# A change to a kernel

A Trainium2 kernel in raw Bass. Each change is traced through the code before it is run; then its result is given, and at the end why.

## The inputs

From the reference program:

~~~python
D_MODEL = 2048
BATCH = 1
SEQ = 256
DEPTH = 1
MEM_LEN = 256
MIX_W = D_MODEL
LRU_W = MIX_W // 4
LRU_BLOCKS = 4
LRU_CONV = 4
LRU_C = 8.0
ML_W = 3 * MIX_W // 8
ML_HEADS = 4
ML_DH = ML_W // ML_HEADS
ML_QKV_BLOCK = 4
ML_CONV = 4
ML_CHUNK = 128
MO_W = MIX_W - LRU_W - ML_W
MO_HEADS = 6
MO_DH = MO_W // MO_HEADS
MOBA_BLOCK = 256
MOBA_TOPK = 3
MOBA_Q_CHUNK = 16
XA_HEADS = 4
XA_DH = 128
XA_W = XA_HEADS * XA_DH
RMS_EPS = 1e-6
LN_EPS = 1e-5
NEG_INF = -1e30
SPLIT_SIZES = (LRU_W, LRU_W, ML_W, ML_W, ML_W, ML_HEADS, ML_HEADS, MO_W, MO_W, MO_W, MO_W)
IN_COLS = sum(SPLIT_SIZES)
SPLIT_POINTS = tuple(int(v) for v in np.cumsum(SPLIT_SIZES)[:-1])
DEPTH_2 = 2
GRID_W = 64
CTX_LEN = 256
N_MIXERS = 2
N_POOL_LAYERS = (DEPTH_2 + N_MIXERS - 1) // N_MIXERS
N_MLA_LAYERS = DEPTH_2 // N_MIXERS
POOL_WIDTH = D_MODEL
POOL_GROUPS = 4
POOL_GROUP_DIM = POOL_WIDTH // POOL_GROUPS
POOL_WINDOWS = (2, 4, 8, 16)
MLA_HEADS = 16
Q_LORA_RANK = 512
KV_LORA_RANK = 512
Q_BLOCK = 128
def setup_inputs(seed=0):
    out = dict(first_inputs(seed))
    for name, value in second_inputs(seed + 1).items():
        if name != "x":
            out[name + "_2"] = value
    return out
def setup_inputs(seed=0):
    import zlib
    import numpy as np
    out = dict(_drawn_inputs(seed))
    spreads = {}
    factors = {'mix_norm_g': 2.87,
     'lru_ba': 8.0,
     'lru_bx': 8.0,
     'ml_conv_b': 5.031,
     'ml_bi': 64.0,
     'ml_norm_g': 7.864,
     'xa_norm_g': 8.0,
     'mem_norm_g': 8.0,
     'ada_b_2': 3.274,
     'pool_b_grp_2': 8.0,
     'mla_q_norm_2': 3.429}
    for name, (base, spread) in spreads.items():
        noise = np.random.default_rng([zlib.crc32(name.encode()), seed]).standard_normal(out[name].shape)
        drawn = base * np.exp(spread * noise) if base else spread * noise
        out[name] = jnp.asarray(drawn.astype(out[name].dtype))
    for name, factor in factors.items():
        out[name] = (out[name] * factor).astype(out[name].dtype)
    return out
~~~

## The kernel

This version passes the check below. Parts that the changes do not touch are left out, as marked.

~~~python
from contextlib import ExitStack
import numpy as np
import concourse.bass as bass
from concourse import mybir
F32 = mybir.dt.float32
F32R = mybir.dt.float32r
ACT = mybir.ActivationFunctionType
ALU = mybir.AluOpType
AX = mybir.AxisListType
P = 128
T = 256
D = 2048
KD = D // P
GW = 512
# ... lines 15 to 40 left out
def plan(steps):
# ... lines 42 to 45 left out
    for p in steps:
        p.chunk0, p.tile0 = chunk, tile
        p.freed = "act" if p.kind in ("copy1", "copy2", "grp", "gain1", "gain2") else "dve"
        p.free0 = count[p.freed]
# ... lines 50 to 87 left out
    of = {
        "mem_g": a["mem_norm_g"][0], "mix_g": a["mix_norm_g"][0], "c": a["c_2"][0], "c_ctx": a["c_ctx_2"],
        "lru_conv_w": a["lru_conv_w"][0], "xa_g": a["xa_norm_g"][0], "final_g": a["final_norm_g"],
        "pre0": a["pre_norm_2"][0], "ada_b0": a["ada_b_2"][0], "ada_b1": a["ada_b_2"][1], "pre1": a["pre_norm_2"][1],
        "post0": a["post_norm_2"][0], "post1": a["post_norm_2"][1], "pool_b": a["pool_b_grp_2"][0],
        "pool_s": a["pool_scale_2"][0], "ml_conv_w": a["ml_conv_w"][0], "ml_conv_b": a["ml_conv_b"][0],
# ... lines 94 to 103 left out
LX, LZ, U, O, Z, G = 40, 44, 48, 54, 60, 66
# ... lines 105 to 116 left out
    def inc(self, ins, *key):
        self.done += 1
        assert self.order[key] == self.done, (key, self.order[key], self.done)
        ins.then_inc(self.sem, 1)
        if self.chain:
            self.chain.wait_ge(self.sem, self.done)
    def wait(self, eng, *key):
        eng.wait_ge(self.sem, self.order[key])
def build(nc, a, out):
# ... lines 126 to 131 left out
    win_b = Product("win_b", w_in, 4, 1, 3, 1, "root1", dest=LX + 24, col0=6 * GW)
    win_c = Product("win_c", w_in, 4, 6, 4, 1, "root1", dest=MIXED, col0=3336, banks=4)
    mixa = Product("mixa", w_out, 2, 4, 4, 1, "add1", half=1, dest=0, korder=[0, 1], banks=2)
    mixo = Product("mixo", w_out, 2, 4, 4, 1, "add1", half=1, dest=0, korder=[2, 3], banks=2)
    xq = Product("xq", wq, 4, 1, 4, 1, "root1", dest=40, banks=5)
    xo = Product("xo", wo, 1, 4, 4, 1, "add1", src="ps", dest=0, banks=6)
# ... lines 138 to 153 left out
    mo = Product("mo", mw_out, 4, 4, 2, 1, "token", width=GW, banks=4)
    pool_chain = [pu[3], pu[2], pg[3], pu[1], pg[2], pu[0], pg[1], pgate[3], pg[0], pgate[2], pgate[1], pgate[0], po]
    products = [kv, win_a, win_b, win_c, mixa, mixo, xq, xo] + pool_chain + [cq, mg01, mg2, ckv, kr, mg3]
    for j in range(8):
        products += [uq[j], ukv[j]]
    products += [mo]
# ... lines 160 to 163 left out
    SPARSE = {win_c: {divmod(c, 4): 2 for c in range(1, 24, 2)},
              mixa: {key: 2 for key in ((0, 0), (0, 1), (1, 1), (2, 0), (2, 1), (3, 1))},
              mixo: {(i, 1): 2 for i in range(4)},
              xq: {(0, 1): 2, (0, 3): 2}, xo: {(1, 0): 2, (3, 0): 2}}
# ... lines 168 to 179 left out
    with ctx:
# ... lines 181 to 189 left out
        BIG = sb("big", [P, NB, T])
# ... lines 191 to 208 left out
        ident = sb("ident", [P, P])
# ... lines 210 to 216 left out
        PB = [ctx.enter_context(nc.psum_tensor(f"bank{i}", [P, 512], F32)) for i in range(8)]
        raw_ready = [[sem(f"raw_ready{n}{h}") for h in range(2)] for n in range(2)]
        hi_ready, lo_ready, chunk_done, tile_done = sem("hi_ready"), sem("lo_ready"), sem("chunk_done"), sem("tile_done")
        dve_freed, act_freed = sem("bank_freed_dve"), sem("bank_freed_act")
# ... lines 221 to 226 left out
        freed = {"dve": dve_freed, "act": act_freed}
        ident_in, blocks_in, mask_in, vec_in = [sem(n + "_in") for n in ("ident", "blockmask", "mlmask", "vectors")]
# ... lines 229 to 278 left out
        def act_high(act, p, i, j):
            c = p.chunk0 + p.chunks * i + j
            slot = c % 2
            for h in range(2):
# ... lines 283 to 286 left out
                for view in packed(p):
                    ins = nc.scalar.activation(view(HI[:, slot, ks, :], False), view(RAW[:, slot, ks, :], True), ACT.Copy)
# ... lines 289 to 324 left out
        def act_evac(act, p, i, only=None):
            for n in range(p.tiles) if only is None else [only]:
                if p.kind == "copy1":
                    wait_tile(act, p, i, n)
                    nc.scalar.activation(dest_ap(p, i, n), PB[p.bank[i, n]][:, 0:T], ACT.Copy).then_inc(act_freed, 1)
                elif p.kind == "copy2":
# ... lines 331 to 338 left out
                    nc.scalar.activation(d, src, ACT.Copy).then_inc(act_freed, 1)
# ... lines 340 to 346 left out
                elif p.kind == "gain2":
# ... lines 348 to 351 left out
                    for q in range(2):
                        nc.scalar.activation(d[:, q * T:(q + 1) * T], bank[:, q * T:(q + 1) * T], ACT.Copy,
# ... lines 354 to 367 left out
        def dve_evac(dve, p, i, only=None):
            for n in range(p.tiles) if only is None else [only]:
                d = dest_ap(p, i, n)
                if p.kind == "sum1":
                    wait_tile(dve, p, i, n)
                    both = PB[p.bank[i, n]][:, :].rearrange("p (s t) -> p t s", s=2)
                    nc.vector.tensor_reduce(d, both, AX.X, ALU.add).then_inc(dve_freed, 1)
                if p.kind == "gate1":
                    dve.wait_ge(gate_ready, p.gate0 + p.tiles * i + n + 1)
                    nc.vector.tensor_tensor(d, d, PB[p.bank[i, n]][:, 0:T], ALU.mult).then_inc(dve_freed, 1)
                elif p.kind == "add1":
                    wait_tile(dve, p, i, n | 1 if p.banks == 2 else n)
                    nc.vector.tensor_tensor(d, own_half(p, PB[p.bank[i, n]], n), d, ALU.add).then_inc(dve_freed, 1)
                elif p.kind == "root1":
                    wait_tile(dve, p, i, n)
                    nc.vector.tensor_tensor(d, PB[p.bank[i, n]][:, 0:T], RM if p is kv else RST[:, :], ALU.mult).then_inc(dve_freed, 1)
                elif p.kind == "latent1":
# ... lines 385 to 387 left out
                    nc.vector.tensor_tensor(d, bank[:, 0:T], RX, ALU.mult).then_inc(dve_freed, 1)
                elif p.kind == "gate2":
                    dve.wait_ge(gate_ready, p.gate0 + n + 1)
                    nc.vector.tensor_tensor(GT(p, n), GT(p, n), PB[p.bank[i, n]][:, :], ALU.mult).then_inc(dve_freed, 1)
                    dve.wait_ge(dve_freed, p.free0 + n + 1)
# ... lines 393 to 416 left out
        def dve_strip_columns(dve):
# ... lines 418 to 423 left out
            nc.vector.tensor_tensor(SUM4[:, :], ident[:, 0:24], ident[:, 32:56], ALU.add).then_inc(strip_columns, 1)
            for n in range(2):
                dve.wait_ge(strip_columns, 4 + n)
                nc.vector.tensor_tensor(SUM4[:, :], SUM4[:, :], ident[:, 64 + 32 * n:88 + 32 * n], ALU.add).then_inc(strip_columns, 1)
# ... lines 428 to 460 left out
        def act_rows(act, turn):
# ... lines 462 to 465 left out
            nc.scalar.activation(ROWS[turn][0:rows_, :], PB[4][0:rows_, :], ACT.Copy).then_inc(rows_moved, 1)
# ... lines 467 to 591 left out
        PRIMED = {"front": [win_c], "cross": [xo]}
# ... lines 593 to 595 left out
        def prime(eng, name, split):
            for p in PRIMED.get(name, []):
                split(eng, p, 0, 0)
# ... lines 599 to 638 left out
        def row_diagonal(diag, sums, h):
            return nc.vector.tensor_scalar(diag[:, h * P:(h + 1) * P], ident[:, :], sums[:, h:h + 1], None, ALU.mult)
# ... lines 641 to 647 left out
        def act_norm_high(act, n, first=0, last=None):
            for k in range(first, n["nk"] if last is None else last):
                act.wait_ge(hf_ready, n["hf0"] + k + 1)
                if n["shift"] is None:
                    nc.scalar.activation(n["dst"](k, 0), hf_tile(n, k), ACT.Copy).then_inc(xh_ready, 1)
# ... lines 653 to 712 left out
        def pe_front(pe):
# ... lines 714 to 736 left out
            pe_product(pe, win_b)
        def act_front(act):
            s = nc.scalar.activation
            act.dma_start(PV[:, :], a["vectors"]).then_inc(vec_in, 16)
            act.dma_start(ident[:, :], a["ident"]).then_inc(ident_in, 16)
# ... lines 742 to 746 left out
            def channels_high(half, t0, gain, q, loaded, name):
                act.wait_ge(loaded[q], 16)
                for k in range(4):
                    ins = s(operand_of(half, q, 0)[:, k, :], tile(t0 + 4 * q + k), ACT.Copy,
# ... lines 751 to 791 left out
            act_product(act, win_b, last=False)
            act_high(act, win_c, 0, 0)
        def dve_front(dve):
# ... lines 795 to 853 left out
            dve_product(dve, win_b, former=win_a)
            dve_low(dve, win_c, 0, 0)
            dve_evac(dve, win_b, 0)
            dve_strip_columns(dve)
        def sp_front(sp):
# ... lines 859 to 872 left out
            sp_product(sp, win_b)
# ... lines 874 to 912 left out
        lru_tap = steps("lru_tap_act", [("c3", b) for b in range(4)])
# ... lines 914 to 989 left out
        order = [("ml", 6), ("lru", 4), ("mo", 6), ("xo", 4), ("pp3", 4), ("pp2", 4), ("pp1", 4), ("pp0", 4), ("py3", 4), ("py2", 4), ("py1", 4), ("py0", 4)]
# ... lines 991 to 994 left out
        def act_split(act, name, k, src, dst):
            nc.scalar.activation(dst, src, ACT.Copy).then_inc(split_hi, 1)
# ... lines 997 to 1010 left out
        fg_in, sel_in, lw_in = sem("forget_rows_in"), sem("sel_in"), sem("lru_w_in")
# ... lines 1012 to 1067 left out
        def pe_mgates(pe):
# ... lines 1069 to 1071 left out
            for q in range(6):
                ins = pe.transpose(PB[7][:, 4 * q:4 * q + 4], QR(q), ident[0:4, 0:4])
# ... lines 1074 to 1099 left out
        def act_projected(act, i):
            s = nc.scalar.activation
            mp_pe.wait(act, "q", i)
            mp_act.inc(s(QTT(i), PB[5][:, 0:T], ACT.Copy), "q", i)
            mp_pe.wait(act, "k", i)
            mp_act.inc(s(tile(KT + i), PB[6][:, 0:T], ACT.Copy, scale=DH ** -0.5), "k", i)
            mp_act.inc(s(KTV[:, i * P:(i + 1) * P], PB[6][:, T:T + P], ACT.Copy, scale=DH ** -0.5), "kt", i)
            mp_pe.wait(act, "v", i)
            mp_act.inc(s(VTV[:, :, i * P:(i + 1) * P], PB[7][:, 0:T].rearrange("p (c f) -> p c f", c=2), ACT.Copy), "v", i)
# ... lines 1109 to 1113 left out
        def act_gate_copy(act, i):
            og_pe.wait(act, "o", i | 1)
            og_so.inc(nc.scalar.activation(SOV[:, :, i * P:(i + 1) * P], gate_bank(i).rearrange("p (c f) -> p c f", c=2),
                                           ACT.Copy), "so", i)
# ... lines 1118 to 1130 left out
        def pe_out_gate(pe, i):
# ... lines 1132 to 1134 left out
            for c in range(2):
                ins = pe.transpose(gate_bank(i)[:, c * P:(c + 1) * P], tile(O + i)[:, c * P:(c + 1) * P], ident[:, :])
# ... lines 1137 to 1212 left out
        def act_states(act, h):
            mh_pe.wait(act, "cs", h)
            for n, (t, r0, r1, off) in enumerate(segs(h)):
                ins = nc.scalar.activation(CS[r0:r1, t, :], PB[CS_BANK[h]][r0:r1, 256 * n:256 * n + 193], ACT.Copy)
# ... lines 1217 to 1253 left out
            v, st = nc.vector, mh_norm
            h, c = units[u]
            hn = HNV[:, c, DH * h:DH * (h + 1)]
            mh_act.wait(dve, "std", u)
            st.inc(v.reciprocal(MV_(u)[:, 1:2], MV_(u)[:, 1:2]), "rs", u)
            st.wait(dve, "rs", u)
            st.inc(v.tensor_scalar(hn, hn, MV_(u)[:, 0:1], MV_(u)[:, 1:2], ALU.subtract, ALU.mult), "hn", u)
        mf_act = steps("mf_act", [("z", i) for i in range(6)])
        mf_dve = steps("mf_dve", [("z", i) for i in range(6)] + [("y", i) for i in range(6)])
        mf_pe = steps("mf_pe", [("t", i) for i in range(6)])
        def finish_bank(i):
            return PB[5 + i // 2][:, (i % 2) * T:(i % 2 + 1) * T]
        def dve_finish(dve, i):
            mf_pe.wait(dve, "t", i | 1)
            mf_dve.inc(nc.vector.scalar_tensor_tensor(tile(Z + i), finish_bank(i), V["ml_g"][:, i:i + 1], tile(Z + i),
                                                      ALU.mult, ALU.mult), "y", i)
        def pe_finish(pe, i):
            mh_norm.wait(pe, "hn", 7)
            for c in range(2):
                ins = pe.transpose(finish_bank(i)[:, c * P:(c + 1) * P], HNV[:, c, i * P:(i + 1) * P], ident[:, :])
            mf_pe.inc(ins, "t", i)
        def pe_beside(pe, c):
            if c == 1:
                pe.wait_ge(lw_in, 32)
                pe_lru(pe, 0)
                pe_lru(pe, 1)
            elif c == 2:
                pe_lru(pe, 2)
                pe_lru(pe, 3)
                pe_out_gate(pe, 0)
                pe_out_gate(pe, 1)
            elif c == 3:
                for i in range(2, 6):
                    pe_out_gate(pe, i)
            elif 5 <= c <= 10:
                pe_project(pe, c - 5)
            elif c == 11:
                pe_mgates(pe)
            elif c == 12:
                for h in range(3):
                    pe_states(pe, h)
            elif c == 13:
                pe_states(pe, 3)
                pe_scores(pe, 0)
                pe_scores(pe, 1)
            elif 14 <= c <= 17:
                u = 2 * (c - 14)
                pe_values(pe, u)
                pe_values(pe, u + 1)
                if u < 6:
                    pe_scores(pe, u + 2)
                    pe_scores(pe, u + 3)
            elif c == 19:
                for i in range(6):
                    pe_finish(pe, i)
        def act_beside(act, c):
            s = nc.scalar.activation
            if c == 0:
                for b in range(4):
                    act_lru_tap(act, b)
                act.dma_start(rF, BIG[4:8, G, :]).then_inc(fg_in, 16)
                lru_act.inc(s(sp4, V["lru_lambda"], ACT.Abs), "abs")
                lru_act.inc(s(sp4, sp4, ACT.Exp, scale=-1.0), "exp")
                for i in range(3):
                    act_out_gate(act, i)
                act_ml_tap(act, 0)
            elif c == 1:
                for i in range(1, 6):
                    act_ml_tap(act, i)
                act_high(act, win_c, 0, 2)
                for i in range(3, 6):
                    act_out_gate(act, i)
                mg_dve.wait(act, "f")
                mg_act.inc(s(rY, rF, ACT.Abs), "abs")
                mg_act.inc(s(rY, rY, ACT.Exp, scale=-1.0), "exp")
            elif c in (2, 3):
                act_lru_gates(act, 2 * c - 4)
                act_lru_gates(act, 2 * c - 3)
            elif c == 4:
                for i in range(6):
                    act_gate_copy(act, i)
                for i in range(5):
                    act_silu(act, i)
            elif c == 5:
                act_silu(act, 5)
            elif 6 <= c <= 11:
                act_projected(act, c - 6)
                if c == 8:
                    for i in range(6):
                        mf_act.inc(s(tile(O + i), tile(Z + i), ACT.Sigmoid), "z", i)
                if c == 10:
                    act_rates(act)
                if c == 11:
                    act_lru_decay(act)
            elif c == 13:
                for h in range(4):
                    act_weights(act, h)
                for h in range(3):
                    act_states(act, h)
            elif c == 14:
                act_states(act, 3)
            elif c == 15:
                for b in range(4):
                    lru_dve.wait(act, "q2", b)
                    lru_act.inc(s(lq(b), lq(b), ACT.Sqrt), "sq", b)
            elif 16 <= c <= 19:
                act_spread(act, 2 * c - 32)
                if c == 18:
                    act_high(act, win_c, 4, 3)
                act_spread(act, 2 * c - 31)
            elif c == 22:
                lru_dve.wait(act, "y", 3)
                for i in range(6):
                    mf_dve.wait(act, "y", i)
                    act_split(act, "ml", i, tile(Z + i), XS[:, 4 + i, 0, T:2 * T])
                act.dma_start(DIST, a["dist"].rearrange("(q p) k -> p q k", p=P)).then_inc(dist_in, 16)
# ... lines 1370 to 1465 left out
        def act_middle(act):
# ... lines 1467 to 1476 left out
            act_high(act, mixo, 0, 0)
            act_moba(act, 8)
        def dve_middle(dve):
# ... lines 1480 to 1496 left out
            dve_low(dve, mixo, 0, 0)
# ... lines 1498 to 1525 left out
        def pe_cross_values(pe, n):
            if n:
                cr_act.wait(pe, "v", n - 1)
            for m in range(4):
                ins = pe.transpose(PB[7][:, m * P:(m + 1) * P], cr_v(2 * n + m // 2)[:, (m % 2) * P:(m % 2 + 1) * P], ident[:, :])
            cr_pe.inc(ins, "v", n)
        def act_cross_values(act, n):
            cr_pe.wait(act, "v", n)
            cr_act.inc(nc.scalar.activation(cr_two(n), PB[7][:, :], ACT.Copy), "v", n)
        def pe_cross(pe):
            def turn(h):
                cr_dve.wait(pe, "nr", h, 1)
                if h >= 2:
                    cr_act.wait(pe, "pt", h - 2)
                for kt in range(2):
                    for qt in range(2):
                        ins = pe.transpose(cr_turned(h)[:, kt * T + qt * P:kt * T + (qt + 1) * P],
                                           CL(h)[:, qt, kt * P:(kt + 1) * P], ident[:, :])
                cr_pe.inc(ins, "t", h)
            def output(h):
                cr_act.wait(pe, "pt", h)
                if h >= 2:
                    pe.wait_ge(split_lo, splits["xo"] + h - 1)
                for kt in range(2):
                    ins = pe.matmul(cr_out(h)[:, 0:T], cr_v(h)[:, kt * P:(kt + 1) * P], CP(h)[:, kt, :],
                                    start=kt == 0, stop=kt == 1)
                cr_pe.inc(ins, "o", h)
            for h in range(HEADS):
                pe.wait_ge(dve_freed, xq.free0 + h + 1)
                for qt in range(2):
                    ins = pe.matmul(cr_scores(h)[:, qt * T:(qt + 1) * T], cr_q(h)[:, qt * P:(qt + 1) * P], cr_k(h),
                                    start=True, stop=True, skip_group_check=True)
                cr_pe.inc(ins, "s", h)
            cr_act.wait(pe, "v", 1)
            turn(0)
            for h in range(HEADS):
                if h + 1 < HEADS:
                    turn(h + 1)
                output(h)
        def act_cross(act):
            s = nc.scalar.activation
            def exponentials(h):
                m = cr_stat(h)
                cr_dve.wait(act, "nm", h)
                if h >= 2:
                    cr_pe.wait(act, "t", h - 2)
                for qt in range(2):
                    cr_act.inc(s(CL(h)[:, qt, :], cr_scores(h)[:, qt * T:(qt + 1) * T], ACT.Exp, bias=m[:, qt:qt + 1], scale=scale_o,
                                 accum_out=m[:, 2 + qt:3 + qt]), "e", h, qt)
            def turned(h):
                cr_pe.wait(act, "t", h)
                if h >= 2:
                    cr_pe.wait(act, "o", h - 2)
                cr_act.inc(s(CP(h).rearrange("p a t -> p (a t)"), cr_turned(h)[:, :], ACT.Copy), "pt", h)
            def high(h):
                cr_pe.wait(act, "o", h)
                act_split(act, "xo", h, cr_out(h)[:, 0:T], cr_operand(h, 0))
            s(small[:, 63:64], EPS, ACT.Exp).then_inc(exp_table, 1)
            prime(act, "cross", act_high)
            exponentials(0)
            exponentials(1)
# ... lines 1587 to 1594 stand in the diff
            high(2)
            high(3)
        def dve_cross(dve):
            v, st = nc.vector, cr_dve
            def maxima(h):
                m = cr_stat(h)
                cr_pe.wait(dve, "s", h)
                st.inc(v.tensor_reduce(m[:, 0:2], cr_scores(h)[:, :].rearrange("p (q t) -> p q t", q=2), AX.X, ALU.max), "mx", h)
                st.inc(v.tensor_scalar(m[:, 0:2], m[:, 0:2], -scale_o, None, ALU.mult), "nm", h)
            def probs(h):
                m = cr_stat(h)
                cr_act.wait(dve, "e", h, 1)
                st.inc(v.reciprocal(m[:, 2:4], m[:, 2:4]), "rs", h)
                for qt in range(2):
                    st.inc(v.tensor_scalar(CL(h)[:, qt, :], CL(h)[:, qt, :], m[:, 2 + qt:3 + qt], None, ALU.mult), "nr", h, qt)
            def low(h):
# ... lines 1611 to 1625 stand in the diff
        mb_zz = steps("moba_z_dve", [("z", h) for h in range(6)])
        mb_pe = steps("moba_pe", [("v", 0), ("v", 1), ("s", 0), ("v", 2), ("s", 1), ("t", 0), ("s", 2), ("t", 1), ("o", 0),
                                  ("s", 3), ("t", 2), ("o", 1), ("s", 4), ("t", 3), ("o", 2), ("s", 5), ("t", 4), ("o", 3),
                                  ("t", 5), ("o", 4), ("o", 5)])
        mb_act = steps("moba_act", [("v", 0), ("v", 1), ("e", 0, 0), ("e", 0, 1), ("v", 2), ("pt", 0)]
                       + [x for h in range(1, 6) for x in (("e", h, 0), ("e", h, 1), ("pt", h))])
        mb_dve = steps("moba_dve", [x for h in range(6) for x in
                                    [("l", h), ("mx", h), ("nm", h)] + ([("o", h - 2)] if h >= 2 else [])
                                    + [("rs", h), ("nr", h, 0), ("nr", h, 1)]] + [("o", 4), ("o", 5)])
        ML = lambda h: BIG[:, 40 + 2 * (h % 2):42 + 2 * (h % 2), :]
        MP = lambda h: BIG[:, 44 + 2 * (h % 2):46 + 2 * (h % 2), :]
        mb_stat = lambda h: AST[:, 4 * (h % 2):4 * (h % 2) + 4]
        mo_operand = lambda h, part: XS[:, 10 + h, part, T:2 * T]
        def pe_moba(pe, c):
            def turn_values(n):
                if n == 2:
                    mb_act.wait(pe, "v", 1)
                for m in range(4):
                    ins = pe.transpose(PB[(6, 7, 7)[n]][:, m * P:(m + 1) * P],
                                       tile(MV[2 * n + m // 2])[:, (m % 2) * P:(m % 2 + 1) * P], ident[:, :])
                mb_pe.inc(ins, "v", n)
            def scores(h):
                if h:
                    mb_dve.wait(pe, "l", h - 1)
                for qt in range(2):
                    ins = pe.matmul(PB[5][:, qt * T:(qt + 1) * T], tile(MQ[h])[:, qt * P:(qt + 1) * P], tile(MK[h]),
                                    start=True, stop=True)
                mb_pe.inc(ins, "s", h)
            def turn_probs(h):
                mb_dve.wait(pe, "nr", h, 1)
                if h:
                    mb_act.wait(pe, "pt", h - 1)
                else:
                    mb_act.wait(pe, "v", 0)
                for kt in range(2):
                    for qt in range(2):
                        ins = pe.transpose(PB[6][:, kt * T + qt * P:kt * T + (qt + 1) * P],
                                           ML(h)[:, qt, kt * P:(kt + 1) * P], ident[:, :])
                mb_pe.inc(ins, "t", h)
            def output(h):
                mb_act.wait(pe, "pt", h)
                if h:
                    mb_dve.wait(pe, "o", h - 1)
                else:
                    mb_act.wait(pe, "v", 2)
                for kt in range(2):
                    ins = pe.matmul(PB[7][:, 0:T], tile(MV[h])[:, kt * P:(kt + 1) * P], MP(h)[:, kt, :],
                                    start=kt == 0, stop=kt == 1)
                mb_pe.inc(ins, "o", h)
            if c == 0:
                pe.wait_ge(dve_freed, win_c.free0 + 24)
                mf_dve.wait(pe, "y", 5)
                turn_values(0)
                turn_values(1)
                scores(0)
# ... lines 1681 to 1693 left out
        def act_moba(act, c):
            s = nc.scalar.activation
            def values(n):
                mb_pe.wait(act, "v", n)
                mb_act.inc(s(BIG[:, MV[2 * n]:MV[2 * n] + 2, :].rearrange("p a t -> p (a t)"), PB[(6, 7, 7)[n]][:, :], ACT.Copy),
                           "v", n)
            def exponentials(h):
                mb_dve.wait(act, "nm", h)
                if h >= 2:
                    mb_pe.wait(act, "t", h - 2)
                for qt in range(2):
                    mb_act.inc(s(ML(h)[:, qt, :], ML(h)[:, qt, :], ACT.Exp, bias=mb_stat(h)[:, qt:qt + 1], scale=scale_o,
                                 accum_out=mb_stat(h)[:, 2 + qt:3 + qt]), "e", h, qt)
            def probs(h):
                mb_pe.wait(act, "t", h)
                if h >= 2:
                    mb_pe.wait(act, "o", h - 2)
                mb_act.inc(s(MP(h).rearrange("p a t -> p (a t)"), PB[6][:, :], ACT.Copy), "pt", h)
            if c == 0:
                act.wait_ge(dve_freed, win_c.free0 + 24)
                for h in range(6):
                    mb_z.inc(s(tile(O + h), tile(MZ[h]), ACT.Sigmoid), "z", h)
            elif c == 1:
                values(0)
                values(1)
                exponentials(0)
            elif c == 2:
                values(2)
                probs(0)
                exponentials(1)
            elif c < 7:
                probs(c - 2)
                exponentials(c - 1)
            elif c == 7:
                probs(5)
                for h in range(4):
                    mb_dve.wait(act, "o", h)
                    act_split(act, "mo", h, tile(MZ[h]), mo_operand(h, 0))
            else:
                for h in (4, 5):
                    mb_dve.wait(act, "o", h)
                    act_split(act, "mo", h, tile(MZ[h]), mo_operand(h, 0))
        def dve_moba(dve, c):
# ... lines 1737 to 1745 left out
            def probs(h):
                mb_act.wait(dve, "e", h, 1)
                st.inc(v.reciprocal(mb_stat(h)[:, 2:4], mb_stat(h)[:, 2:4]), "rs", h)
                for qt in range(2):
                    st.inc(v.tensor_scalar(ML(h)[:, qt, :], ML(h)[:, qt, :], mb_stat(h)[:, 2 + qt:3 + qt], None, ALU.mult),
                           "nr", h, qt)
# ... lines 1752 to 1759 left out
            elif c < 7:
# ... lines 1761 to 1765 left out
                probs(c - 1)
            elif c == 7:
                output(4)
            else:
                for h in range(4):
                    dve_split(dve, "mo", h, tile(MZ[h]), mo_operand(h, 1), mo_operand(h, 0))
                output(5)
                for h in (4, 5):
                    dve_split(dve, "mo", h, tile(MZ[h]), mo_operand(h, 1), mo_operand(h, 0))
# ... lines 1775 to 1817 left out
        def pe_mixo(pe):
# ... lines 1819 to 1821 left out
            for c in range(8):
                i, j = divmod(c, 2)
                if c < 2:
                    pe.wait_ge(split_lo, splits["mo"] + (2, 6)[c])
                pe_chunk(pe, mixo, i, j, slab_after(mixo, i, j))
# ... lines 1827 to 1840 left out
        def act_mixo(act):
            s = nc.scalar.activation
            def operand(i):
                for n in range(4):
                    k = 4 * i + n
                    act.wait_ge(dve_freed, mixo.free0 + k + 1)
                    mix_act.inc(s(XS[:, k, 0, 0:T], tile(k), ACT.Copy, scale=V["xa_g"][:, k:k + 1]), "h", k)
# ... lines 1848 to 1850 left out
            act.wait_ge(split_lo, splits["mo"] + 6)
# ... lines 1852 to 1855 left out
            for c in range(8):
                i, j = divmod(c, 2)
                if c:
                    act_high(act, mixo, i, j)
# ... lines 1860 to 1868 left out
            for j in range(4):
# ... lines 1870 to 1872 left out
                if j == 1:
                    act.wait_ge(chunk_done, 2 * (mixo.chunk0 + 8))
# ... lines 1875 to 1883 left out
        def dve_mixo(dve):
# ... lines 1885 to 1893 left out
            for c in range(8):
                i, j = divmod(c, 2)
                if c:
                    dve_low(dve, mixo, i, j)
                if i and j == 0:
                    dve_evac(dve, mixo, i - 1)
                if i and j == 1:
                    operand(i - 1)
                dve_ada(dve, mixo, i, j)
            for j in range(4):
                dve_low(dve, xq, 0, j)
                if j == 0:
# ... lines 1906 to 1910 left out
                    dve_evac(dve, mixo, 3)
# ... lines 1912 to 1930 left out
        def pe_xo(pe):
# ... lines 1932 to 1934 left out
            pe.wait_ge(split_lo, splits["xo"] + 4)
            for i in range(4):
                pe_chunk(pe, xo, i, 0, slab_after(xo, i, 0))
# ... lines 1938 to 1951 left out
        def act_xo(act):
            def squares(i):
                for n in range(4):
                    k = 4 * i + n
                    act.wait_ge(dve_freed, xo.free0 + k + 1)
# ... lines 1957 to 1960 left out
            for i in range(4):
                if unprimed(xo, i, 0):
                    act_high(act, xo, i, 0)
# ... lines 1964 to 1975 left out
        def dve_xo(dve):
# ... lines 1977 to 1979 left out
            for i in range(4):
                if unprimed(xo, i, 0):
                    dve_low(dve, xo, i, 0)
                if i == 1:
                    dve_operand(dve, norms["pre0c"], 12, 16)
                if i:
                    dve_evac(dve, xo, i - 1)
                    fold(i - 1)
                dve_ada(dve, xo, i, 0)
            dve_low(dve, pu[3], 0, 0)
            dve_evac(dve, xo, 3)
# ... lines 1991 to 2016 left out
        def dve_pool(dve, g, n):
            v, st = nc.vector, pool_dve
            w, left = 2 ** (g + 1), 2 ** g
            dve.wait_ge(act_freed, pu[g].free0 + n + 1)
# ... lines 2021 to 2253 left out
        def act_po_latents(act):
            po_dve.wait(act, "s", 11)
            for n in range(4):
                k, d = 12 + n, dest_ap(po, 3, n)
                po_pe.wait(act, "x", n // 2)
                nc.scalar.activation(d[:, 0:T], po_region(0, n), ACT.Copy, scale=MODS[:, 4, k:k + 1])
                po_act.inc(nc.scalar.activation(tile(72 + n), po_region(0, n), ACT.Square), "x", n)
        def act_po_context(act, n):
            k, d = 12 + n, dest_ap(po, 3, n)
            wait_tile(act, po, 3, n | 1)
            nc.scalar.activation(d[:, T:2 * T], po_region(1, n), ACT.Copy, scale=MODS[:, 5, k:k + 1])
# ... lines 2265 to 2269 left out
        def dve_po_context_sums(dve):
            for n in range(4):
                dve.wait_ge(act_freed, po.free0 + 12 + n + 1)
# ... lines 2273 to 2275 left out
        def act_shift_columns(act, k0, k1):
# ... lines 2277 to 2279 left out
            nc.scalar.activation(out_, shift, ACT.Copy).then_inc(shift_high, 1)
# ... lines 2281 to 2284 left out
        def act_raw_operand(act, g):
            post_dve.wait(act, "x", g)
            for k in range(4 * (3 - g), 4 * (3 - g) + 4):
                nc.scalar.activation(XS[:, k, 0, 0:T], tile(k), ACT.Copy, scale=MODS[:, 0, k:k + 1]).then_inc(raw_high, 1)
# ... lines 2289 to 2294 left out
        def dve_po_sum(dve, k):
            if k == 0:
                return
            dve.wait_ge(act_freed, po.free0 + k + 1)
# ... lines 2299 to 2309 left out
        def act_latents(act):
# ... lines 2311 to 2356 left out
            for j in range(4):
# ... lines 2358 to 2366 left out
                if j == 1:
                    act.wait_ge(dve_freed, cq.free0 + 4)
# ... lines 2369 to 2374 left out
            for j in range(4):
# ... lines 2376 to 2378 left out
                if j == 1:
                    act.wait_ge(act_freed, ckv.free0 + 4)
# ... lines 2381 to 2477 left out
        def pe_latents(pe):
# ... lines 2479 to 2530 left out
            for j in range(4):
                pe_chunk(pe, mg3, 0, j)
                if j == 1:
                    post_act.wait(pe, "rkv")
                    pe.wait_ge(rope_in, 48)
                    pe.wait_ge(act_freed, kr.free0 + 1)
# ... lines 2537 to 2572 left out
        before = lambda j, u, n: divmod(4 * j + u - n, 4)
        def pe_pairs(pe):
# ... lines 2575 to 2586 left out
            def probs(a, u):
                la_dve.wait(pe, "nr", a, u)
                if u:
                    la_act.wait(pe, "pt", a, u - 1)
                else:
                    la_act.wait(pe, "v", a, 1)
                for kt in range(4):
                    ins = pe.transpose(PB[7][:, kt * P:(kt + 1) * P], PP[u % 2][:, kt * P:(kt + 1) * P], ident[:, :])
                la_pe.inc(ins, "t", a, u)
# ... lines 2596 to 2604 left out
            for j in range(10):
# ... lines 2606 to 2618 left out
                if att:
                    pe.wait_ge(act_freed, uq[a].free0 + 3)
                    pe.wait_ge(act_freed, ukv[a].free0 + 4)
# ... lines 2622 to 2624 left out
                    for h in range(2):
                        if a:
                            la_act.wait(pe, *(("e", a - 1, 3), ("pt", a - 1, 3))[h])
                        for kt in range(4):
                            ins = pe.transpose(PB[6 + h][:, kt * P:(kt + 1) * P], v_of(a, h)[:, kt * P:(kt + 1) * P], ident[:, :])
# ... lines 2630 to 2641 left out
                if att:
                    probs(a, 0)
                product(ukv, 1)
                if att:
                    output(a, 0)
                    scores(a, 2)
                    probs(a, 1)
                product(ukv, 2)
                beside_last(2)
                if att:
                    output(a, 1)
                    scores(a, 3)
                    probs(a, 2)
                product(ukv, 3)
                if att:
                    output(a, 2)
                    probs(a, 3)
        def act_pairs(act):
            s = nc.scalar.activation
            def exponentials(a, u):
                m = AST[:, 2 * (u % 2):2 * (u % 2) + 2]
                la_dve.wait(act, "nm", a, u)
                b, w = before(a, u, 2)
                if b >= 0:
                    la_pe.wait(act, "t", b, w)
                la_act.inc(s(PP[u % 2], PB[5 + u % 2][:, :], ACT.Exp, bias=m[:, 0:1], scale=mla_scale, accum_out=m[:, 1:2]),
                           "e", a, u)
            def transposed(a, u):
# ... lines 2670 to 2673 left out
                la_act.inc(s(PPT[u % 2], PB[7][:, :], ACT.Copy), "pt", a, u)
            act_high(act, ukv[0], 0, 0)
            for j in range(10):
                a = j - 1
                att = 0 <= a < 8
                if j == 9:
                    act_high(act, mo, 1, 0)
                if j >= 2:
                    la_dve.wait(act, "o", j - 2, 3)
                    la_act.inc(s(XS[:, 2 * j - 4:2 * j - 2, 0, 0:T], OT, ACT.Copy), "hi", j - 2)
                if att:
                    for h in range(2):
# ... lines 2686 to 2688 left out
                        la_act.inc(s(VA[h].rearrange("p k d -> p (k d)"), PB[6 + h][:, :], ACT.Copy), "v", a, h)
# ... lines 2690 to 2692 left out
                if att:
                    exponentials(a, 0)
                if j < 8:
                    act_evac(act, uq[j], 0, 2)
                    act_high(act, uq[j + 1] if j < 7 else mo, 0, 0)
                if j == 8:
                    act_high(act, mo, 0, 2)
                if att:
                    exponentials(a, 1)
# ... lines 2702 to 2705 left out
                if att:
                    exponentials(a, 2)
# ... lines 2708 to 2710 left out
                if j == 8:
                    act_high(act, mo, 0, 3)
                if att:
                    exponentials(a, 3)
# ... lines 2715 to 2721 left out
                if j == 7:
                    act_high(act, mo, 0, 1)
        def dve_pairs(dve):
# ... lines 2725 to 2730 left out
            def probs(a, u):
                m = AST[:, 2 * (u % 2):2 * (u % 2) + 2]
                la_act.wait(dve, "e", a, u)
                st.inc(v.reciprocal(m[:, 1:2], m[:, 1:2]), "rs", a, u)
                st.inc(v.tensor_scalar(PP[u % 2], PP[u % 2], m[:, 1:2], None, ALU.mult), "nr", a, u)
# ... lines 2736 to 2741 left out
            for j in range(10):
# ... lines 2743 to 2749 left out
                if j == 9:
                    dve_low(dve, mo, 1, 0)
# ... lines 2752 to 2763 left out
                if j == 8:
                    dve_low(dve, mo, 0, 1)
                if on:
                    dve_evac(dve, uq[j], 0, 2)
                if att:
                    probs(a, 0)
                if j < 8:
                    dve_low(dve, uq[j + 1] if j < 7 else mo, 0, 0)
                if j == 8:
                    dve_low(dve, mo, 0, 2)
# ... lines 2774 to 2780 left out
                if att:
                    probs(a, 1)
# ... lines 2783 to 2786 left out
                if j == 8:
                    dve_low(dve, mo, 0, 3)
                if att:
                    probs(a, 2)
# ... lines 2791 to 2794 left out
                if att:
                    probs(a, 3)
# ... lines 2797 to 2799 left out
        def sp_pairs(sp):
            sp_chunk(sp, uq[0], 0, 0)
            sp_chunk(sp, ukv[0], 0, 0)
            for j in range(8):
                sp_chunk(sp, uq[j + 1] if j < 7 else mo, 0, 0)
                sp_unit(sp, UNITS[uq[j].name, 0, 0][0])
                if j < 7:
                    sp_chunk(sp, ukv[j + 1], 0, 0)
                else:
                    sp_chunk(sp, mo, 0, 1)
                sp_unit(sp, UNITS[uq[j].name, 0, 0][1])
                sp_unit(sp, UNITS[ukv[j].name, 0, 0][0])
                sp_unit(sp, UNITS[ukv[j].name, 0, 0][1])
        out_ready = sem("out_ready")
        XT = BIG[:, 16:32, :].rearrange("p (a k) t -> p a (k t)", a=2)
        YT = BIG[:, 48:64, :].rearrange("p (a k) t -> p a (k t)", a=2)
        piece = lambda n: (n // 2, n % 2, slice(GW * (n // 2), GW * (n // 2 + 1)))
        UNUSED = wide(67)
        SQS = small[:, 4:12].rearrange("p (i h) -> p h i", h=2)
        RT, SPARK = small[:, 0:2], small[:, 2:3]
        xt_pe = steps("x_turned_pe", [("t", n) for n in range(8)])
        xt_act = steps("x_turned_act", [("c", n) for n in range(8)])
        end_act = steps("end_act", [("q", i, h) for i in range(3) for h in range(2)] + [("spark",)]
                        + [(x, *y) for h in range(2) for x, y in (("q", (3, h)), ("r", (h,)))])
        end_dve = steps("end_dve", [(x, h) for h in range(2) for x in ("s", "r")])
        def pe_tokens(pe, i, j):
            c = mo.chunk0 + 4 * i + j
            slot, end = c % 2, (i, j) == (3, 3)
            def part(h, n):
                if j == 0 and h == 0:
                    pe_bank(pe, mo, i, n)
                    if (i, n) == (1, 1):
                        gate_dve.wait(pe, "b", 3)
                bank = PB[mo.bank[i, n]][:, :]
                for k in (2 * h, 2 * h + 1):
                    x = XS[:, KC * j + k, :, n * P:(n + 1) * P]
                    pe.matmul(bank, x[:, 0, :], HI[:, slot, k, :], start=j == 0 and k == 0, stop=False, skip_group_check=True)
                    pe.matmul(bank, x[:, 0, :], LO[:, slot, k, :], start=False, stop=False, skip_group_check=True)
                    ins = pe.matmul(bank, x[:, 1, :], HI[:, slot, k, :], start=False, stop=j == 3 and k == 3,
                                    skip_group_check=True)
                return ins
            if end:
                for n in range(2):
                    for h in range(2):
                        pe.wait_ge(lo_ready, 2 * c + h + 1)
                        ins = part(h, n)
                    if n:
                        ins.then_inc(chunk_done, 2)
                    else:
                        ins.then_inc(tile_done, 1)
                return
            for h in range(2):
                pe.wait_ge(lo_ready, 2 * c + h + 1)
                ins = part(h, 0)
                if h == 1 and j == 3:
                    ins.then_inc(tile_done, 1)
# ... lines 2856 to 2865 stand in the diff
            end_act.inc(nc.scalar.activation(UNUSED, PB[mo.bank[i, h]][:, :], ACT.Square, accum_out=SQS[:, h, i:i + 1]), "q", i, h)
        def act_mo(act):
            s = nc.scalar.activation
            for i in range(4):
                for j in range(4):
                    c = 4 * i + j
                    if c >= 5:
                        act_high(act, mo, i, j)
                    if j == 0 and i:
                        for h in range(2):
                            act_squares(act, i - 1, h)
# ... lines 2877 to 2883 stand in the diff
                end_dve.wait(act, "s", h)
                end_act.inc(s(RT[:, h:h + 1], RT[:, h:h + 1], ACT.Sqrt, bias=EPS, scale=1.0 / D), "r", h)
        def dve_by_gates(dve, i, h):
            end_act.wait(dve, "q", i, h)
            cols = slice(GW * i, GW * (i + 1))
            nc.vector.tensor_tensor(halves(YT[:, h, cols]), halves(PB[mo.bank[i, h]][:, :]), GATE[i], ALU.mult).then_inc(dve_freed, 1)
        def dve_mo(dve):
            v = nc.vector
            for i in range(4):
                for j in range(4):
                    if 4 * i + j >= 5:
                        dve_low(dve, mo, i, j)
                    if j == 0 and i:
                        for h in range(2):
                            dve_by_gates(dve, i - 1, h)
            for h in range(2):
                end_act.wait(dve, "q", 3, h)
                end_dve.inc(v.tensor_reduce(RT[:, h:h + 1], SQS[:, h, :], AX.X, ALU.add), "s", h)
                dve_by_gates(dve, 3, h)
                end_act.wait(dve, "r", h)
                end_dve.inc(v.reciprocal(RT[:, h:h + 1], RT[:, h:h + 1]), "r", h)
                dve.wait_ge(dve_freed, mo.free0 + 7 + h)
                for i in range(4):
                    cols = slice(GW * i, GW * (i + 1))
                    xt_act.wait(dve, "c", 2 * i + h)
                    v.scalar_tensor_tensor(XT[:, h, cols], YT[:, h, cols], RT[:, h:h + 1], XT[:, h, cols],
                                           ALU.mult, ALU.add).then_inc(out_ready, 1)
        def pe_mo(pe):
            la_act.wait(pe, "hi", 7)
            la_dve.wait(pe, "lo", 7)
            for c in range(3, 16):
                pe_tokens(pe, *divmod(c, 4))
                if 4 <= c <= 11:
                    pe_turn_x(pe, c - 4)
        def sp_out(sp):
            for n in range(8):
                h, cols = n // 4, slice(GW * (n % 4), GW * (n % 4 + 1))
                sp.wait_ge(out_ready, n + 1)
                sp.dma_start(out[0, h * P:(h + 1) * P, cols], XT[:, h, cols]).then_inc(out_done, 16)
            sp.wait_ge(out_done, 16 * 8)
        STAGES = ["front", "middle", "mixo", "cross", "xo", "latents",
                  "pairs", "mo"]
# ... lines 2926 to 2932 stand in the diff
            sp_front(sp)
            sp_product(sp, win_c)
            for p in [mixa, mixo, xq, xo] + pool_chain + [cq, mg01, mg2, ckv, kr, mg3]:
                sp_product(sp, p)
            sp_pairs(sp)
            for c in range(2, 16):
                sp_chunk(sp, mo, *divmod(c, 4))
            sp_out(sp)
        @block.gpsimd
        def _(pool):
            pool.dma_start(gb[0:4, 0:1], a["ml_bi"].rearrange("l h -> h l")).then_inc(gb_in, 16)
            pool.dma_start(gb[0:4, 1:2], a["ml_bf"].rearrange("l h -> h l")).then_inc(gb_in, 16)
            pool_gate_rows(pool)
        @block.scalar
        def _(act):
            for name, st in all_steps:
                if name.endswith("_act"):
                    st.chain = act
            stages_ = dict(front=act_front, middle=act_middle, mixo=act_mixo,
                           cross=act_cross, xo=act_xo, latents=act_latents, pairs=act_pairs, mo=act_mo)
            run(act, "act", stages_)
        @block.vector
        def _(dve):
            for name, st in all_steps:
                if name.endswith("_dve"):
                    st.chain = dve
            stages_ = dict(front=dve_front, middle=dve_middle,
                           mixo=dve_mixo, cross=dve_cross, xo=dve_xo, latents=dve_latents, pairs=dve_pairs,
                           mo=dve_mo)
            run(dve, "dve", stages_)
        @block.tensor
        def _(pe):
            stages_ = dict(front=pe_front, middle=pe_middle, mixo=pe_mixo,
                           cross=pe_cross, xo=pe_xo, latents=pe_latents, pairs=pe_pairs, mo=pe_mo)
            run(pe, "pe", stages_)
def constants():
    p = np.arange(P)
    t = np.arange(T)
    dist = t[None, :] - t[:, None]
    freqs = 10000.0 ** (-np.arange(16, dtype=np.float32) / np.float32(16))
    pos = np.stack([t // 64, t % 64]).astype(np.float32)
    axis, part, f = (p % 64) // 32, (p % 32) // 16, p % 16
    ang = pos[axis, :] * freqs[f].astype(np.float32)[:, None]
    rot = np.zeros((P, P), np.float32)
    partner = np.where(part == 0, p + 16, p - 16)
    rot[partner, p] = np.where(part == 0, -1.0, 1.0)
    edges = []
    for w in (2, 4, 8, 16):
        left = w // 2
        counts = np.minimum(t + w - left, T) - np.maximum(t - left, 0)
        edges.append((w / counts)[np.r_[0:8, T - 8:T]])
    return {
        "ident": np.eye(P, dtype=np.float32),
        "blockmask": (p[:, None] // 4 == p[None, :] // 4).astype(np.float32),
        "mlmask": np.where(p[:, None] <= p[None, :], 0.0, NEG).astype(np.float32),
# ... lines 2988 to 3012 left out
~~~

## The check

Each version is built for the chip and then run in the instruction-level simulator with its race detector on. The run must end, and the outputs must be finite and agree with the reference within bounds. A version can fail by a data race, a semaphore race, a deadlock, NaN or inf, wrong values, a read of memory that it has not written, or a refusal by the build. The simulator fills memory that was never written with NaN and refuses most reads of bytes that still belong to an earlier tile.

## Change 1, to the kernel above

~~~diff
--- before.py
+++ after.py
@@ -1587,8 +1587,8 @@
             turned(0)
             exponentials(2)
             turned(1)
+            exponentials(3)
             high(0)
-            exponentials(3)
             turned(2)
             high(1)
             turned(3)
@@ -1611,15 +1611,15 @@
                 dve_split(dve, "xo", h, cr_out(h)[:, 0:T], cr_operand(h, 1), cr_operand(h, 0))
             maxima(0)
             maxima(1)
-            prime(dve, "cross", dve_low)
             probs(0)
             maxima(2)
             probs(1)
             maxima(3)
+            probs(2)
             low(0)
-            probs(2)
+            probs(3)
+            prime(dve, "cross", dve_low)
             low(1)
-            probs(3)
             low(2)
             low(3)
         mb_z = steps("moba_z_act", [("z", h) for h in range(6)])
@@ -2856,10 +2856,10 @@
                 part(h, 1).then_inc(chunk_done, 1)
         def pe_turn_x(pe, n):
             k4, h, _ = piece(n)
-            if n:
-                xt_act.wait(pe, "c", n - 1)
+            if n >= 4:
+                xt_act.wait(pe, "c", n - 4)
             for m in range(4):
-                ins = pe.transpose(PB[4][:, m * P:(m + 1) * P], BIG[:, 4 * k4 + m, h * P:(h + 1) * P], ident[:, :])
+                ins = pe.transpose(PB[4 + n % 4][:, m * P:(m + 1) * P], BIG[:, 4 * k4 + m, h * P:(h + 1) * P], ident[:, :])
             xt_pe.inc(ins, "t", n)
         def act_squares(act, i, h):
             wait_tile(act, mo, i, h)
@@ -2877,7 +2877,7 @@
                     if 6 <= c <= 13:
                         n = c - 6
                         xt_pe.wait(act, "t", n)
-                        xt_act.inc(s(XT[:, n % 2, piece(n)[2]], PB[4][:, :], ACT.Copy), "c", n)
+                        xt_act.inc(s(XT[:, n % 2, piece(n)[2]], PB[4 + n % 4][:, :], ACT.Copy), "c", n)
             end_act.inc(s(SPARK, EPS, ACT.Sqrt), "spark")
             for h in range(2):
                 act_squares(act, 3, h)
@@ -2926,7 +2926,7 @@
         def run(eng, me, stage_fn):
             for name in STAGES:
                 stage_fn[name](eng)
-                if name not in ("middle", "mixo","cross", "xo", "latents", "pairs", "mo"):
+                if name not in ("front", "middle", "mixo","cross", "xo", "latents", "pairs", "mo"):
                     stage_end(eng, me)
         @block.sync
         def _(sp):
~~~

### Trace

1. Hunks in order.
- `act_cross`: `exponentials(3)` moves ahead of `high(0)`. Touches `cr_act`, `split_hi`, CL(3), `cr_scores(3)`, `cr_out(0)`.
- `dve_cross`: the priming `dve_low` moves behind `probs(3)`; `probs(2)` passes `low(0)`; `probs(3)` passes `low(1)`. Touches `lo_ready`, `split_lo`, `cr_dve`.
- `pe_turn_x`: bank 4 becomes `4 + n % 4`; the wait becomes "c" n-4.
- `act_mo`: reads the same rotated bank.
- `run`: "front" joins the names that skip `stage_end`.

2. Does the asserted order in `inc` still hold? `high` and `low` count on `split_hi` and `split_lo`, not on `cr_act` or `cr_dve`. Without them ACT still gives e0, e1, pt0, e2, pt1, e3, pt2, pt3. DVE still gives the sequence maxima 0, maxima 1, probs 0, maxima 2, probs 1, maxima 3, probs 2, probs 3. Both orders are unchanged.

3. Can the cross stage stall?
- e3 needs nm 3 and t 1; t 1 needs nr 1, and DVE issues all of these before `low(0)`.
- `high(0)` needs o 0, which needs pt 0. `low(0)` then runs.
- PE's turn(2) needs nr 2 and pt 0; output(2) needs `split_lo` +1, from `low(0)`. turn(3) needs nr 3, from e3, now earlier on ACT. output(3) needs +2, from `low(1)`.
- `low(1)` follows the priming `dve_low`, whose high half ACT issued at the stage's start. PE asks for the xo chunk only in `pe_xo`.
No cycle appears.

4. Is a bank exposed? nr 2 formerly came after `low(0)`, so turn(2) implied that `cr_out(0)` had been read. Now turn(2) lacks that guarantee; output(2) has it, from `pe.wait_ge(split_lo, splits["xo"] + h - 1)`. Turned banks have their own wait, "pt" h-2. The definitions of `cr_turned` and `cr_out` are left out; the separate waits fit separate pairs, and no overlap is shown.

5. Turning x: n=0..3 write banks 4, 5, 6, 7 without a wait; n=4 writes bank 4 after c 0, n=7 bank 7 after c 3. ACT reads the same index after t n, at c=6..13. Reuse is ordered. Are banks 5 to 7 free of attention? `pe_mo` begins with `la_act.wait(pe, "hi", 7)`, which ACT issues after "o" (7, 3); the last exponential and "pt" precede that. Gate rows: PE passed `gate_dve.wait(pe, "b", 3)` in chunk 4, before n=0. The first group of the mo accumulation already runs beside attention on 5 to 7, and later groups run beside the old bank 4, so its four banks likely lie elsewhere. Sources are tiles 0 to 15, XT is 16 to 31. Transposes are [128,128] fp32 into a 2 KiB bank, legal.

6. Now the removed `stage_end` after front. Its body is left out; it is called by each of ACT, DVE and PE with its name, consistent with a join. What did it order? `win_b` has `dest=LX + 24`, so 64, three tiles: 64, 65, 66, and G is 66. The writer is `dve_evac(dve, win_b, 0)`, root1, incrementing `dve_freed`. It comes near the end of `dve_front`, after `dve_low(dve, win_c, 0, 0)`.

7. Who reads tile 66 first? ACT, in `act_beside` c == 0: four `act_lru_tap(act, b)`, then `act.dma_start(rF, BIG[4:8, G, :]).then_inc(fg_in, 16)`. No printed wait on `dve_freed` stands before it. ACT's front ends in `act_high(act, win_c, 0, 0)`, whose two-slot scheme (`slot = c % 2`) involves at most an older chunk's completion, not DVE's evacuation of win_b's last tile. So ACT may issue the DMA before DVE's evacuation of that tile is complete.

8. Could `act_lru_tap` close it? Its body is left out. It works on LRU tiles 40 to 43 from win_a; a wait for those would be win_a's count, below win_b's third tile. The later stage, already without a join, opens with `act.wait_ge(dve_freed, win_c.free0 + 24)` in `act_moba`; the c == 0 branch prints no counterpart. The Trainium skill's overview says the engines have their own streams and meet only through semaphores, and its DMA page puts any wait on the issuing sequencer. Nothing printed orders DVE's write of partitions 4 to 7 of tile 66 with this read.

9. Remaining dependence: `SUM4` has `strip_columns` increments, readers not printed. Pool's streams never pass through `run`.

10. Weighing: the cross reorder and bank rotation hold on printed lines. The lost front join leaves the forget-row DMA unordered with the evacuation of tile 66, unless an omitted line waits for it. The forecast is a data race on that tile, ahead of any wrong or NaN value it would carry.

Verdict before the run: it fails with a data race (chance of passing: 36 in 100).

### Result

The version failed with a data race.

~~~text
RaceCondition: Single-core race (core 0)
READ(big) without proper synchronization with prior op WRITE(big) which is DVE instruction #252, but this READ is only synchronized with DVE instructions through #247. The current op is SDMA packets on HWDGE queue of Activation (qActDynamicHW) engines 0,1,2,3 (#11 on engine 0).
Prior Instruction I-4694 : DVE TensorTensor wait:S[chunk_done]>=72 out=[dt.float32@big_set+16896:[[19968, 128], [1, 256]]] in=[dt.float32@bank6_set:[[512, 128], [1, 256]], dt.float32@rstd_set:[[256, 128], [1, 256]]] op=AluOpType.mult  update:S[bank_freed_dve]++1
Current Instruction I-1556 : ACT DMACopy wait:S[lru_tap_act]>=4 out=[dt.float32@scratch_49_set+13568:[[16384, 4], [1, 256]]] in=[dt.float32@big_set+96768:[[19968, 4], [1, 256]]] queue=qActDynamicHW mode=Copy oob_is_err=True cce_op=AluOpType.bypass single_packet=False ant_dge_precooked=False  update:S[forget_rows_in]+=16
~~~

## Trying a fix

Steps 6 and 7 found it. DVE's write at 16896 = 66 × 256 is `win_b`'s third root1 result from `bank6`; ACT's DMA reads 96768 = 4 × 19968 + 16896, partition 4 of tile `G`. The repair supplies a wait for `dve_freed` at `win_b.free0 + 3` before `act_beside` reads that tile.

~~~diff
--- before.py
+++ after.py
@@ -1310,4 +1310,5 @@
             s = nc.scalar.activation
             if c == 0:
+                act.wait_ge(dve_freed, win_b.free0 + 3)
                 for b in range(4):
                     act_lru_tap(act, b)
~~~

`win_b` has one group of three tiles, so `win_b.free0 + 3` counts its last evacuation, and the DMA is issued after it. ACT has already issued the high half that DVE's preceding `dve_low` needs, so no cycle appears. Standing before the taps, the wait likely also covers whatever PE starts from them. The main risk is another pair in left-out middle code that the front join ordered; passing is somewhat likelier than not. Chance of passing: 64 in 100.

The patched version passed the check.

The run confirms that one wait clears the reported race and shows no further fault; the patched version was not run on a chip. It cures the fault and keeps every part of the change. Placed ahead of the four taps, it orders more than the DMA needs and gives up their overlap with `win_b`'s evacuation; directly before the DMA is the narrower place, not run. That it also covers PE's work from the taps was a guess at left-out lines.

## Why change 1 failed

The rule comes from the Trainium skill's overview: engines run their own streams and are ordered only through semaphores. The DMA's own wait belongs to ACT's tap chain, which says nothing of DVE's last evacuation. Before the change, `run` called `stage_end(eng, me)` on ACT, DVE and PE after the front stage, and the edited name list skips that call. The body of `stage_end` is left out; that it ordered the two follows from the kernel passing with the call and racing without it. A chip has the same missing order and could copy stale forget-gate rows; how often was not run.

The trace in hindsight. The forecast was right, and steps 6 and 7 decided it. The message confirms the tile, the four partitions and both engines.

One clause of step 8 is loose: `act_moba` is called from `act_middle` and its wait counts win_c's 24 evacuations, so it stands inside the middle stage and does not open a later one; the missing counterpart at c == 0 is still real. Step 8 rested on the left-out body of `act_lru_tap`, and step 6 on that of `stage_end`. The result settles the first: the taps carry no sufficient wait. The patched version restores no `stage_end` and passes, which settles the doubts of steps 4, 5 and 9 as far as this check goes: the cross reorder, the bank rotation and the `SUM4` readers passed together with the added wait, though none was run alone.

To carry over. When a join between stages is removed, list the reads and writes before it on each engine and DMA queue. For every later access, on the same engine (TensorE's own pairs mostly apart) or on another engine or queue, that conflicts with one of them, a read of what was written, a write over what was read or written, or any access by another engine to the same PSUM bank and quadrant, find the semaphore wait, the chain of waits or, on the same engine, the explicit drain that orders it after that access. A wait on the evacuation's own count is the shortest such chain.
